# A change to a kernel

A Trainium2 kernel in raw Bass. Each change is traced through the code before it is run; then its result is given, and at the end why.

## The inputs

From the reference program:

~~~python
D_MODEL = 1024
BATCH = 1
SEQ = 256
DEPTH = 2
DEC_BATCH = 8
DEC_SEQ = 1
PAST_LEN = 2048
PAGE_SIZE = 128
N_LAYERS_A = (DEPTH + 1) // 2
N_LAYERS_B = DEPTH // 2
DN_HEADS = 8
DN_DK = 128
DN_DV = 128
DN_QK_W = DN_HEADS * DN_DK
DN_V_W = DN_HEADS * DN_DV
CONV_WIDTH = 4
CONV_CH = 2 * DN_QK_W + DN_V_W
CHUNK = 64
POOL_WINDOWS = (2, 4, 8, 16)
POOL_GROUPS = len(POOL_WINDOWS)
POOL_W = D_MODEL
POOL_GW = POOL_W // POOL_GROUPS
POOL_BUF = max(POOL_WINDOWS) - 1
N_MEM = 256
X_HEADS = 4
X_DH = 128
X_W = X_HEADS * X_DH
D_FF = 2816
N_EXPERTS = 8
TOP_K = 2
D_FF_EXPERT = 3584
A_IN_W = CONV_CH + DN_V_W + 2 * DN_HEADS + X_W
A_MIX_W = DN_V_W + X_W
B_IN_W = POOL_W + X_W
B_MIX_W = POOL_W + X_W
EPS = 1e-6
kernel_name = "hybrid_deltanet_pool_memxattn_decode_step"
_drawn_inputs = setup_inputs
def setup_inputs(seed: int = 0) -> dict:
    key = jax.random.key(seed)
    ks = iter(jax.random.split(key, 40))
    def nrm(shape, scale):
        return jax.random.normal(next(ks), shape, jnp.float32) * scale
    def gain(shape):
        return 1.0 + nrm(shape, 0.1)
    na, nb = N_LAYERS_A, N_LAYERS_B
    return {
        'x_prompt': nrm((BATCH, SEQ, D_MODEL), 1.0),
        'x_sample': nrm((DEC_BATCH, DEC_SEQ, D_MODEL), 1.0),
        'state_dn': nrm((na, DEC_BATCH, DN_HEADS, DN_DK, DN_DV), 0.1),
        'state_dn_conv': nrm((na, DEC_BATCH, CONV_WIDTH - 1, CONV_CH), 1.0),
        'state_pool': nrm((nb, DEC_BATCH, POOL_BUF, POOL_W), 1.0),
        'cache_mem_k': nrm((DEPTH, DEC_BATCH, N_MEM, X_HEADS, X_DH), 1.0),
        'cache_mem_v': nrm((DEPTH, DEC_BATCH, N_MEM, X_HEADS, X_DH), 1.0),
        'mem_prompt': nrm((BATCH, N_MEM, D_MODEL), 1.0),
        'a_norm1': gain((na, D_MODEL)),
        'a_w_in': nrm((na, D_MODEL, A_IN_W), D_MODEL ** -0.5),
        'a_conv_w': nrm((na, CONV_WIDTH, CONV_CH), CONV_WIDTH ** -0.5),
        'a_a_log': jnp.log(jax.random.uniform(next(ks), (na, DN_HEADS), jnp.float32, 1.0, 16.0)),
        'a_dt_bias': -4.0 + nrm((na, DN_HEADS), 0.5),
        'a_o_norm': gain((na, DN_DV)),
        'a_w_out': nrm((na, A_MIX_W, D_MODEL), A_MIX_W ** -0.5),
        'a_norm2': gain((na, D_MODEL)),
        'a_ffn_wi': nrm((na, D_MODEL, 2 * D_FF), D_MODEL ** -0.5),
        'a_ffn_wo': nrm((na, D_FF, D_MODEL), D_FF ** -0.5),
        'b_norm1': gain((nb, D_MODEL)),
        'b_w_in': nrm((nb, D_MODEL, B_IN_W), D_MODEL ** -0.5),
        'b_pool_w': nrm((nb, POOL_GROUPS, POOL_GW, POOL_GW), POOL_GW ** -0.5),
        'b_pool_scale': gain((nb, POOL_W)),
        'b_w_out': nrm((nb, B_MIX_W, D_MODEL), B_MIX_W ** -0.5),
        'b_norm2': gain((nb, D_MODEL)),
        'b_router': nrm((nb, D_MODEL, N_EXPERTS), D_MODEL ** -0.5),
        'b_moe_wi': nrm((nb, N_EXPERTS, D_MODEL, 2 * D_FF_EXPERT), D_MODEL ** -0.5),
        'b_moe_wo': nrm((nb, N_EXPERTS, D_FF_EXPERT, D_MODEL), D_FF_EXPERT ** -0.5),
        'm_norm': gain((DEPTH, D_MODEL)),
        'm_w_k': nrm((DEPTH, D_MODEL, X_W), D_MODEL ** -0.5),
        'm_w_v': nrm((DEPTH, D_MODEL, X_W), D_MODEL ** -0.5),
        'final_norm': gain((D_MODEL,)),
    }
def setup_inputs(seed=0):
    import zlib
    import numpy as np
    out = dict(_drawn_inputs(seed))
    spreads = {}
    factors = {}
    for name, (base, spread) in spreads.items():
        noise = np.random.default_rng([zlib.crc32(name.encode()), seed]).standard_normal(out[name].shape)
        drawn = base * np.exp(spread * noise) if base else spread * noise
        out[name] = __import__('jax').numpy.asarray(drawn.astype(out[name].dtype))
    for name, factor in factors.items():
        out[name] = (out[name] * factor).astype(out[name].dtype)
    return out
~~~

## The kernel

This version passes the check below. Parts that the changes do not touch are left out, as marked.

~~~python
from contextlib import ExitStack
import numpy as np
import concourse.bass as bass
from concourse import mybir
F32 = mybir.dt.float32
F32R = mybir.dt.float32r
I32 = mybir.dt.int32
ALU = mybir.AluOpType
ACT = mybir.ActivationFunctionType
AX = mybir.AxisListType.X
P = 128
D = 1024
KD = D // P
SEQ, NS = 256, 8
T = SEQ + NS
H = 8
NCH = SEQ // P
CW = 4
CT = 24
PRE = CW - 1 + SEQ + CW * NS
ACTW = PRE - (CW - 1)
S0 = SEQ + CW - 1
XH = 4
NM = 256
# ... lines 25 to 28 left out
FT = FF // P
# ... lines 30 to 35 left out
PW = 15
PCOL = PW + SEQ + (PW + 1) * NS
EPS = 1e-6
DCH = 2048
DRAW = 2
DSET = 2
ARENA = DRAW * DCH + DSET * 2 * DCH
WREG = 28672
PERX = 42
NUP, NDOWN = 28, 14
XCH = 2048
XRAW = 7
XSET = 3
# ... lines 49 to 59 stand in the diff
DENSE = [(kind, i) for kind, n, _, _ in KINDS for i in range(n)]
ND = len(DENSE)
AT = {c: n for n, c in enumerate(DENSE)}
WIDTH = {kind: w for kind, _, w, _ in KINDS}
SPLIT = {kind: x for kind, _, _, x in KINDS}
HALVED = [n for n, (kind, _) in enumerate(DENSE) if SPLIT[kind]]
TURN = {n: q for q, n in enumerate(HALVED)}
RUN = {n: ("mkv", "a_in").count(k) or 2 * ("a_out", "wi", "wo", "b_in").count(k) or 3 for n, (k, _) in enumerate(DENSE)}
CHUNKS = {"aout": "a_out", "wo": "wo", "bout": "b_out"}
CIDENT, CTRI, CSTRI, CNEG, CLVL = 0, P, 2 * P, 3 * P, 4 * P
# ... lines 70 to 75 left out
GTAP = 65
GALOG = GTAP + CT * CW
GDT = GALOG + H
GN = GDT + H
def build(nc, ins, outs):
    ctx = ExitStack()
    with ctx:
# ... lines 83 to 87 left out
        gains = sb("gains", GN)
        wba = sb("wba", KD * 16)
        router = sb("router", KD * E)
        ones = sb("ones", P)
        epsc = sb("epsc", 1)
        pick = sb("pick", 63)
# ... lines 94 to 96 left out
        ubuf = sb("ubuf", KD * T)
        base = (nc.sbuf_base + 63) // 64 * 64
        sb("weights", WREG + 32)
        def at(name, off, n, dt):
            return nc.alloc_sbuf_tensor_at(name, [P, n], dt, offset=base + 4 * off)
        ring = at("ring", 0, WREG, F32)
# ... lines 103 to 110 left out
        PP = [ctx.enter_context(nc.psum_tensor(f"PP{i}", [P, 1024], F32)) for i in range(4)]
        def bank(b):
            return PP[b // 2][:, (b % 2) * 512:(b % 2) * 512 + 512]
        ident = consts[:, CIDENT:CIDENT + P]
        tri = consts[:, CTRI:CTRI + P]
# ... lines 116 to 120 left out
        def cut(buf, at, n):
            return buf[:, at:at + n]
        arena = ARENA
        pre = cut(ring, arena, CT * PRE).rearrange("p (m c) -> p m c", m=CT)
# ... lines 125 to 135 left out
        uh = [None, at("uh1", arena + 2 * FT * T, KD * T, F32R)]
        ul = [None, at("ul1", arena + 2 * FT * T + KD * T, KD * T, F32R)]
# ... lines 138 to 147 left out
        gen = gat_("gen", 0, GEN)
        uh[0], ul[0] = gat_("uh0", 1056, KD * T, F32R), gat_("ul0", 8968 + 4688, KD * T, F32R)
# ... lines 150 to 154 left out
        cq = cut(gen, 0, XH * T).rearrange("p (m c) -> p m c", m=XH)
        cat = cut(gen, 1056, 12 * T).rearrange("p (m c) -> p m c", m=12)
        mk = [cut(gen, 4224 + 2048 * i, 1024) for i in range(2)]
        mv = [cut(gen, 5248 + 2048 * i, 1024) for i in range(2)]
        convio = cut(gen, 8320, 648)
        SC = 8968
        SCN = GEN - SC
        memT = cut(gen, 1056, KD * NM).rearrange("p (k t) -> p k t", k=KD)
        sq = cut(gen, SC, KD * T)
        rt = cut(gen, SC + 2112, 264)
# ... lines 165 to 179 stand in the diff
        Tb = [cut(gen, SC, 1024), cut(ubuf, 1024, 1024)]
        Ub = [cut(gen, SC + 1024, 1024), cut(ubuf, 0, 1024)]
        vtok = [cut(gen, SC + 2048, 1024), cut(ring, 1024, 1024)]
        ktail = [cut(gen, SC + 3072, 1024), cut(ring, 3072, 1024)]
# ... lines 184 to 228 left out
        posx = cut(ring, tail + 608, 3)
        cnt8 = cut(ring, tail + 624, 16)
        first, far = (cut(ring, tail + 640 + 24 * i, 24) for i in range(2))
        place = cut(ring, tail + 688, 6)
# ... lines 233 to 238 stand in the diff
        rows = nc.dram_tensor("slot_rows", ((NST + 1) * P, D), F32).ap()
        step_rows = rows.rearrange("(a p) n -> a p n", p=P)
# ... lines 241 to 244 left out
        gx, gax, ge, gl, gg, gb = (cut(small, 48 + 24 * i, 24).rearrange("p (t c) -> p t c", t=3)
                                   for i in range(6))
        gea = cut(small, 192, 8)
        gd = cut(small, 200, 128)
        cG, cnG, cdl, ceG, ctail, ceGl, cbeG = (cut(small, 328 + 16 * i, 16) for i in range(7))
        sgb = cut(small, 440, 128)
# ... lines 251 to 254 left out
        sgt = cut(small, 600, 128)
        cgt = cut(small, 728, 32)
        raw_loaded = [sem(f"raw_loaded{i}") for i in range(XRAW)]
        slot_loaded = [sem(f"slot_loaded{i}") for i in range(DRAW)]
        names = {}
        def s(name):
            if name not in names:
                names[name] = sem(name)
            return names[name]
        block = ctx.enter_context(nc.Block())
# ... lines 265 to 271 stand in the diff
            eng.wait_ge(slot_loaded[n % DRAW], 16 * (n // DRAW + 1))
            return draw[n % DRAW][:, 0:WIDTH[DENSE[n][0]]]
# ... lines 274 to 276 left out
        def dense_high(a, n):
            x, q = arrived(a, n), TURN[n]
            if q >= DSET:
                name, count = read_by(HALVED[q - DSET])
                a.wait_ge(s(name), count)
# ... lines 282 to 293 left out
        def new_state(v, r):
            for g in range(4):
                v.wait_ge(s("sd_outer"), 4 * r + g + 1)
                for q in range(4):
                    n = 16 * r + 4 * q + g
                    sl = state[:, n * P:(n + 1) * P]
                    ins_ = v.scalar_tensor_tensor(out=sl, in0=sl, scalar=sgb[:, n:n + 1], in1=bank(4 + g)[:, q * P:(q + 1) * P],
                                                  op0=ALU.mult, op1=ALU.add)
                ins_.then_inc(s("state_new"), 1)
        @block.sync
        def _(sp):
            sp.dma_start(memT, ins["mem"].rearrange("p (k t) -> p k t", k=KD)).then_inc(s("mem_loaded"), 16)
            sp.dma_start(gains[:, :], ins["gains"]).then_inc(s("gains_loaded"), 16)
            for n, (kind, i) in enumerate(DENSE):
                if n == 2:
                    sp.dma_start(hbuf[:, :], ins["x"]).then_inc(s("x_loaded"), 16)
                    sp.dma_start(consts[:, :], ins["consts"]).then_inc(s("consts_loaded"), 16)
                    sp.dma_start(router[:, :], ins["router"]).then_inc(s("consts_loaded"), 16)
# ... lines 312 to 317 stand in the diff
                        sl = slice(x * DCH, (x + 1) * DCH)
                        sp.dma_start(state[:, sl], ins["state"][x]).then_inc(s("state_loaded"), 16)
                if (kind, i) == ("a_out", 0):
# ... lines 321 to 323 left out
                if (kind, i) == ("b_in", 4):
                    sp.wait_ge(s("wo_mm"), 2 * KD)
                    for x in range(4):
                        sp.dma_start(raw_of(x), ins["kc1"][x]).then_inc(raw_loaded[x], 16)
                if (kind, i) == ("b_out", 0):
                    for x in range(4):
                        sp.wait_ge(s("cache_mm"), 9 + x)
                        sp.dma_start(raw_of(x), ins["vc1"][x] if x else ins["pool"][0]).then_inc(raw_loaded[x], 16)
                if n >= DRAW:
                    old = n - DRAW
                    name, count = ("d_lo", TURN[old] + 1) if SPLIT[DENSE[old][0]] else read_by(old)
# ... lines 335 to 364 left out
            for t in range(3):
                n = P if t < 2 else NS
                sp.wait_ge(s("y_done"), t + 1)
                sp.dma_start(outs["y"][t * P:t * P + n], y1[t][0:n, :]).then_inc(s("y_sent"), 16)
# ... lines 369 to 375 left out
        def _(pool):
            pool.memset(ones[:, :], 1.0).then_inc(s("ones_set"), 1)
            pool.memset(epsc[:, :], EPS).then_inc(s("ones_set"), 1)
            pool.memset(pick[:, 0:31], 0.0).then_inc(s("ones_set"), 1)
# ... lines 380 to 399 stand in the diff
                pool.dma_start(step_rows[i].rearrange("p (j n) -> p j n", j=4), zrow.unsqueeze(1).to_broadcast([P, 4, 256]))\
                    .then_inc(s("rows_zeroed"), 16)
            for i in range(4):
                pool.wait_ge(s("state_new"), 4 * (i + 1))
                pool.dma_start(outs["state"][i], state[:, i * DCH:(i + 1) * DCH]).then_inc(s(f"state_stored{i // 2}"), 16)
            pool.wait_ge(s("S_done"), 2)
            pool.dma_start(outs["S"], Sb).then_inc(s("S_stored"), 16)
            pool.wait_ge(s("S_stored"), 16)
            pool.memset(diag_b, 0.0).then_inc(s("diag_zero"), 1)
            pool.dma_start(poolbuf, ins["poolbuf"]).then_inc(s("poolbuf_loaded"), 16)
# ... lines 410 to 437 left out
        def _(a):
            own = [0]
            def link(ins_):
                own[0] += 1
                ins_.then_inc(s("act_own"), 1)
                a.wait_ge(s("act_own"), own[0])
# ... lines 444 to 458 left out
            def next_high(n):
                q = TURN[n] + DSET
                if q < len(HALVED) and RUN[HALVED[q]] == RUN[n]:
                    dense_high(a, HALVED[q])
# ... lines 463 to 473 left out
            for g in range(16):
# ... lines 475 to 489 left out
                if g == 9:
                    high(uh[0], u, T, range(KD), lambda k: a.wait_ge(s("norm_u"), 2 * KD + k + 1))
# ... lines 492 to 494 left out
            a.wait_ge(s("zeroed"), 1)
# ... lines 496 to 498 left out
            a.activation(gb, gba[:, :, 0:8], ACT.Exp, scale=-1.0).then_inc(s("gate_exp"), 1)
            a.activation(gea, gains[:, GALOG:GALOG + H], ACT.Exp).then_inc(s("gate_exp"), 1)
            a.wait_ge(s("gate_ax"), 1)
            link(a.activation(ge, gax, ACT.Exp, scale=-1.0))
# ... lines 503 to 536 stand in the diff
            def prompt_exp(l, t):
                a.wait_ge(s("att_max"), 3 * l + t + 1)
                for x in range(XH):
                    a.activation(Pr[l][:, t * 1024 + x * NM:t * 1024 + (x + 1) * NM], PP[t][:, x * NM:(x + 1) * NM], ACT.Exp,
                                 bias=anm[:, t * 4 + x:t * 4 + x + 1], scale=P ** -0.5,
                                 accum_out=asum[:, t * 4 + x:t * 4 + x + 1]).then_inc(s("att_exp"), 1)
            def prompt_turned(l, t, src):
                a.wait_ge(s("att_tr"), 3 * l + t + 1)
                a.activation(PrT[l].rearrange("p (n t c) -> p n t c", t=2, c=P)[:, :, t, :],
                             src[:, :].rearrange("p (n c) -> p n c", c=P), ACT.Copy).then_inc(s("att_pt"), 1)
            def sample_exp(l, src):
                a.wait_ge(s("att_max"), 3 * l + 3)
                a.activation(P32[l], src[:, 0:NM], ACT.Exp, bias=anm[:, 0:1], scale=P ** -0.5,
                             accum_out=asum[:, 0:1]).then_inc(s("att_exp"), 1)
            def sample_weights(l, src):
                a.wait_ge(s("att_tr"), 3 * l + 3)
                a.activation(p_diag[l].rearrange("p (m f) -> p m f", m=MT * XH)[:, :, 0:NS * NS:NS + 1],
                             src[:, 0:MT * P].rearrange("p (m r) -> p m r", r=32)[:, :, 0:NS], ACT.Copy).then_inc(s("sat_in"), 1)
# ... lines 555 to 576 stand in the diff
                    a.wait_ge(s("dl_mt"), 1)
                for x in range(H):
                    a.activation(DTb[:, x * P:(x + 1) * P], (MLb[0], Ub[1])[c][:, x * P:(x + 1) * P], ACT.Exp,
                                 bias=cnG[:, c * H + x:c * H + x + 1]).then_inc(s("dl_dt"), 1)
                a.activation(Xb[c], PP[2 * c][:, :], ACT.Exp).then_inc(s("dl_eg"), 1)
# ... lines 582 to 707 left out
            a.wait_ge(s("att_o"), 4)
# ... lines 709 to 712 left out
            for t in range(KD - DSET):
# ... lines 714 to 721 stand in the diff
                    a.wait_ge(s(name), st * n + ((q if q < NUP else q - NUP) + 1))
# ... lines 723 to 727 left out
            a.wait_ge(s("zeroed"), 5)
# ... lines 729 to 735 left out
            a.activation(rr[1], rr[1], ACT.Exp).then_inc(s("gate_exp"), 1)
# ... lines 737 to 775 left out
        def _(v):
            own = [0]
            def link(ins_):
                own[0] += 1
                ins_.then_inc(s("dve_own"), 1)
                v.wait_ge(s("dve_own"), own[0])
# ... lines 782 to 787 left out
            def next_low(n):
                q = TURN[n] + DSET
                if q < len(HALVED) and RUN[HALVED[q]] == RUN[n]:
                    dense_low(v, HALVED[q])
# ... lines 792 to 840 left out
            dg8 = ident[0:NS, 0:NS].unsqueeze(2).to_broadcast([NS, NS, H])
            for i, val in enumerate((gg, gb)):
                v.tensor_tensor(gd[0:NS, 64 * i:64 * i + 64].rearrange("p (b x) -> p b x", x=H),
# ... lines 844 to 891 stand in the diff
                v.tensor_scalar(anm[:, 4 * t:4 * t + 4], amx[:, 4 * t:4 * t + 4], -(P ** -0.5), None, ALU.mult)\
                    .then_inc(s("att_max"), 1)
            def prompt_share(l, t):
                v.wait_ge(s("att_exp"), 9 * l + 4 * t + 4)
                link(v.reciprocal(ars[:, 4 * t:4 * t + 4], asum[:, 4 * t:4 * t + 4]))
                pt = Pr[l][:, 1024 * t:1024 * (t + 1)].rearrange("p (m c) -> p m c", m=XH)
                v.tensor_tensor(pt, pt, ars[:, 4 * t:4 * t + 4].unsqueeze(2).to_broadcast([P, XH, NM]), ALU.mult)\
                    .then_inc(s("att_p"), 1)
            def sample_max(l, src):
                v.wait_ge(s("cache_mm"), 8 * l + 4)
                link(v.reduce_max(amx[:, 0:1], src[:, 0:NM], AX))
                v.tensor_scalar(anm[:, 0:1], amx[:, 0:1], -(P ** -0.5), None, ALU.mult).then_inc(s("att_max"), 1)
            def sample_share(l):
# ... lines 905 to 917 stand in the diff
                return b.rearrange("p (m c) -> p m c", m=H)
            def cols64(m0):
                return act[:, m0:m0 + H, S0:S0 + CW * (NS - 1) + 1:CW].rearrange("p x b -> p b x")
# ... lines 921 to 926 left out
            v.wait_ge(s("conv_state"), 2)
            v.wait_ge(s("att_o"), 2)
# ... lines 929 to 1274 left out
        def _(t_):
# ... lines 1276 to 1287 left out
            def weights(n, nk):
                pe.wait_ge(s("d_lo"), TURN[n] + 1)
                return [x.rearrange("p (k c) -> p k c", k=nk) for x in halves(n)]
            def tile(out, w, col, moving, n, ks, first=True, last=True, ready=None):
                for i, (kw, km) in enumerate(ks):
                    if ready is not None:
                        pe.wait_ge(s("m_lo"), ready(i))
                    mm = split_product(out, [x[:, kw, col:col + P] for x in w],
                                       [x[:, km * n:(km + 1) * n] for x in moving],
                                       first and i == 0, last and i == len(ks) - 1)
                return mm
# ... lines 1299 to 1301 left out
            for g in range(16):
# ... lines 1303 to 1321 left out
                mm.then_inc(s("mkv_mm"), 1)
            pe.wait_ge(s("mem_kv"), 16)
            pe.wait_ge(s("consts_loaded"), 48)
# ... lines 1325 to 1329 left out
                    mm = pe.matmul(bank(1)[0:n, 16 * t:16 * t + 16], u[:, k, t * P:t * P + n], wb[:, k, :],
                                   start=(k == 0), stop=(k == KD - 1))
# ... lines 1332 to 1368 stand in the diff
                                   mk[l][:, x * NM:(x + 1) * NM], start=True, stop=True)
                mm.then_inc(s("att_mm"), 1)
            def turn_shares(l, t, out):
                pe.wait_ge(s("att_p"), 3 * l + t + 1)
                for n in range(XH * MT):
                    mm = pe.transpose(out[:, n * P:(n + 1) * P], Pr[l][:, t * 1024 + n * P:t * 1024 + (n + 1) * P], ident)
                mm.then_inc(s("att_tr"), 1)
            def attended(l):
# ... lines 1377 to 1381 left out
                mm.then_inc(s("att_o"), 1)
            def cached_scores(l, i, w, out):
                for b in range(2 * i, 2 * i + 2):
                    for x in range(XH):
                        at_, n = ((b % 2) * XH + x) * NM, NS if b else 32
                        mm = pe.matmul(out[32 * x:32 * x + n, 0:NM], q_diag[l][:, (x * NS + b) * NS:(x * NS + b) * NS + n],
                                       w[:, at_:at_ + NM], start=(b == 0), stop=(b == NS - 1))
                mm.then_inc(s("cache_mm"), 1)
            def turn_sample(l, out):
                pe.wait_ge(s("att_p"), 3 * l + 3)
                for m in range(MT):
                    mm = pe.transpose(out[:, m * P:(m + 1) * P], P32[l][:, m * P:(m + 1) * P], ident)
                mm.then_inc(s("att_tr"), 1)
            def cached_values(l, i, w, out):
                for b in range(2 * i, 2 * i + 2):
                    for m in range(MT):
                        for x in range(XH):
                            col, n = ((b % 2) * MT + m) * 512 + x * P, NS if b or m else 32
                            at_ = ((m * XH + x) * NS + b) * NS
                            mm = pe.matmul(out[32 * x:32 * x + n, 0:P], p_diag[l][:, at_:at_ + n], w[:, col:col + P],
                                           start=(b == 0 and m == 0), stop=(b == NS - 1 and m == MT - 1))
                mm.then_inc(s("cache_mm"), 1)
# ... lines 1404 to 1424 stand in the diff
                return slice(x * P, (x + 1) * P)
            def grow(c, out):
                for x in range(H):
                    mm = pe.matmul(out[:, head(x)], gg[:, c, x:x + 1].to_broadcast([P, P]), tri, start=True, stop=True)
# ... lines 1429 to 1433 left out
            def brow(c, out):
                for x in range(H):
                    mm = pe.matmul(out[:, head(x)], gb[:, c, x:x + 1].to_broadcast([P, P]), ident, start=True, stop=True)
                mm.then_inc(s("dl_brow"), 1)
            def tokens(c, m0, out):
# ... lines 1439 to 1448 stand in the diff
            tokens(0, 16, PP[1])
            pe.wait_ge(s("dl_neg"), 1)
# ... lines 1451 to 1760 left out
def kernel(**inputs):
# ... lines 1762 to 1767 left out
    def tiles(w, per):
        k, n = w.shape
        return w.reshape(k // P, P, n // per, per).transpose(2, 1, 0, 3).reshape(n // per, P, -1)
# ... lines 1771 to 1774 left out
    w_in = f["a_w_in"][0]
    split = CT * P + H * P
# ... lines 1777 to 1783 left out
    J, I = i[:, None], i[None, :]
# ... lines 1785 to 1790 left out
    gains = np.concatenate([col(f["a_norm1"]), col(f["a_norm2"]), col(f["b_norm1"]), col(f["b_norm2"]),
# ... lines 1792 to 1795 left out
    arrays = {
# ... lines 1797 to 1800 left out
        "gfin": rows(f["final_norm"]),
        "wba": w_in[:, split:split + 16].reshape(KD, P, 16).transpose(1, 0, 2).reshape(P, -1),
# ... lines 1803 to 1809 stand in the diff
        "wi": ffa,
        "wo": f["a_ffn_wo"][0].reshape(2, FT // 2, P, KD, P).transpose(3, 0, 2, 1, 4).reshape(2 * KD, P, -1),
        "b_in": tiles(np.concatenate([f["b_w_in"][0][:, D:]] + [f["b_w_in"][0][:, m * P:(m + 1) * P] for m in POOL_ORDER], axis=1), 256),
# ... lines 1813 to 1823 left out
    ins = {}
    sent = {}
    for name, a in arrays.items():
        a = np.ascontiguousarray(a)
        sent[f"in_{name}"] = a
        ins[name] = nc.dram_tensor(f"in_{name}", a.shape, F32, kind="ExternalInput").ap()
    outs = {n: nc.dram_tensor(f"out_{n}", sh, F32, kind="ExternalOutput").ap() for n, sh in shapes.items()}
# ... lines 1831 to 1834 left out
    S = o["S"].reshape(P, H, P).transpose(1, 0, 2)[None, None]
# ... lines 1836 to 1839 left out
    st = o["state"].reshape(4, P, 16, P).transpose(0, 2, 1, 3).reshape(1, NS, H, P, P)
# ... lines 1841 to 1843 left out
~~~

## The check

Each version is built for the chip and then run in the instruction-level simulator with its race detector on. The run must end, and the outputs must be finite and agree with the reference within bounds. A version can fail by a data race, a semaphore race, a deadlock, NaN or inf, wrong values, a read of memory that it has not written, or a refusal by the build. The simulator fills memory that was never written with NaN and refuses most reads of bytes that still belong to an earlier tile.

## Change 1, to the kernel above

~~~diff
--- before.py
+++ after.py
@@ -49,11 +49,14 @@
 assert PERX % XRAW == 0 and PERX % XSET == 0
 TURNED = {4 * f + 10: f for f in range(FE // 512 - 1)} | {32: FE // 512 - 1}
 NLVL = 7
-KINDS = [("mkv", 8, 2048, True), ("a_in", 18, 2048, True), ("kc0", 4, 2048, False), ("vc0", 4, 2048, False),
+KINDS = [("mkv", 8, 2048, True), ("a_in", 18, 2048, True),
          ("a_out", 8, 12 * P, True), ("wi", 22, 2048, True),
          ("wo", 16, FT // 2 * P, True), ("b_in", 6, 2048, True), ("vc1", 1, 2048, False), ("b_out", 8, 12 * P, True)]
 POOL_ORDER = [6, 7, 4, 5, 2, 3, 0, 1]
-B_BANK = [4, 5, 6, 7] + [6, 7] * 4
+A_BANK = [4, 5, 6, 7] + [6, 7] * 16
+B_BANK = A_BANK[:12]
+AQ, AZ = 4, 28
+EARLIER = [2, 2, 2, 2, 3, 3, 2]
 OUT_BANK = [2, 3, 0, 1, 4, 5, 6, 7]
 OUT_ORDER = [6, 7, 4, 5, 8, 9, 10, 11, 2, 3, 0, 1]
 OUT_NEED = [2, 3, 4, 5, 6, 6, 6, 6, 7, 8, 9, 10]
@@ -165,15 +168,16 @@
         rs = cut(gen, SC + 2376, 264)
         memn = [cut(gen, SC + 2640 + 2048 * i, 2048).rearrange("p (k t) -> p k t", k=KD) for i in range(2)]
         assert 2640 + 4096 <= SCN
-        sqq = cut(gen, SC, 2 * H * ACTW)
-        l2root = cut(gen, SC + 2 * H * ACTW, ACTW)
-        l2inv = cut(gen, SC + (2 * H + 1) * ACTW, ACTW)
-        Pr = [cut(gen, SC, 2048), cut(gen, SC + 3192, 2048)]
-        PrT = [cut(gen, SC + 2048, 2048), cut(ubuf, 0, 2048)]
-        P32 = [cut(gen, SC + 64, 256), cut(gen, SC + 7168, 256)]
-        O32 = [cut(gen, SC + 320, P), cut(gen, SC + 7424, P)]
+        sqq = [cut(gen, SC + ACTW * i, ACTW) for i in range(8)]
+        l2root = cut(gen, SC + 6800, ACTW)
+        l2inv = cut(gen, SC + 6800 + ACTW, ACTW)
+        Pr = [cut(ubuf, 0, 2048), cut(gen, SC + 3192, 2048)]
+        PrT = [cut(gen, SC + 8 * ACTW, 2048), cut(ubuf, 0, 2048)]
+        assert 8 * ACTW + 2048 <= 4688
+        P32 = [cut(ubuf, 64, 256), cut(gen, SC + 7168, 256)]
+        O32 = [cut(ubuf, 320, P), cut(gen, SC + 7424, P)]
         DQ, DP = XH * NS * NS, MT * XH * NS * NS
-        q_diag = [cut(gen, SC + 6400, DQ), cut(gen, SC + 6400, DQ)]
+        q_diag = [cut(gen, SC + 6800 + 2 * ACTW, DQ), cut(gen, SC + 6400, DQ)]
         p_diag = [PrT[0][:, 0:DP], cut(gen, SC + 6400 + DQ, DP)]
         diag_b = cut(gen, SC + 6400, DQ + DP)
         kq_diag = cut(gen, 4224, 2 * DBH * 16)
@@ -233,6 +237,7 @@
         share = cut(ring, tail + 696, 6)
         ysum, yroot, yinv = (cut(ring, tail + 704 + 4 * i, 3) for i in range(3))
         place_i = at("place_i", tail + 720, 6, I32)
+        idle = [cut(ring, o, 2048) for o in (ARENA + CT * (PRE + ACTW), ARENA + CT * PRE + 2 * H * ACTW, ARENA + 2 * H * PRE)]
         zrow = cut(ring, ARENA + CT * (PRE + ACTW) + H * T, 256)
         assert ARENA + CT * (PRE + ACTW) + H * T + 256 <= WREG and ARENA + 2 * FT * T + 2 * KD * T <= ARENA + CT * (PRE + ACTW) + H * T
         NST = ROUNDS * E
@@ -265,7 +270,6 @@
         def read_by(n):
             kind, i = DENSE[n]
             return {"mkv": ("mkv_mm", 2 * (i + 1)), "a_in": ("ain_mm", 2 * (i + 1)),
-                    "kc0": ("cache_mm", i + 1), "vc0": ("cache_mm", i + 5),
                     "a_out": ("aout_mm", i + 1), "wi": ("wi_mm", i + 1), "wo": ("wo_mm", i + 1),
                     "b_in": ("bin_mm", 2 * (i + 1)), "vc1": ("cache_mm", 13), "b_out": ("bout_mm", i + 1)}[kind]
         def arrived(eng, n):
@@ -312,6 +316,28 @@
                     sp.dma_start(wba[:, :], ins["wba"]).then_inc(s("consts_loaded"), 16)
                 if n == 2:
                     sp.dma_start(convio[:, 0:576], ins["convbuf"]).then_inc(s("convbuf_loaded"), 16)
+                def cached(kind_, x, home_):
+                    sp.dma_start(idle[home_], ins[kind_][x]).then_inc(raw_loaded[4 + home_], 16)
+                if (kind, i) == ("a_in", 2):
+                    cached("kc0", 0, 0)
+                    cached("kc0", 1, 1)
+                if (kind, i) == ("a_in", 3):
+                    sp.wait_ge(s("mkv_mm"), 16)
+                    cached("kc0", 2, 2)
+                if (kind, i) == ("a_in", 6):
+                    sp.wait_ge(s("cache_mm"), 1)
+                    cached("kc0", 3, 0)
+                    sp.wait_ge(s("cache_mm"), 2)
+                    cached("vc0", 0, 1)
+                if (kind, i) == ("a_in", 7):
+                    sp.wait_ge(s("cache_mm"), 3)
+                    cached("vc0", 1, 2)
+                if (kind, i) == ("a_in", 8):
+                    sp.wait_ge(s("cache_mm"), 4)
+                    cached("vc0", 2, 0)
+                if (kind, i) == ("a_in", 9):
+                    sp.wait_ge(s("cache_mm"), 5)
+                    cached("vc0", 3, 1)
                 if (kind, i) == ("a_out", 0):
                     sp.wait_ge(s("ain_mm"), 36)
                     for x in range(4):
@@ -380,20 +406,19 @@
             pool.memset(pick[:, 32:63], 0.0).then_inc(s("ones_set"), 1)
             pool.memset(pick[:, 31:32], 1.0).then_inc(s("ones_set"), 1)
             pool.memset(zrow, 0.0).then_inc(s("ones_set"), 1)
+            pool.memset(q_diag[0], 0.0).then_inc(s("diag_zero"), 1)
             def store(dst, src):
                 pool.dma_start(dst, src).then_inc(s("outputs_stored"), 16)
             pool.wait_ge(s("mem_kv"), 16)
             for l in range(2):
                 pool.dma_start(outs["mk"][l], mk[l]).then_inc(s("kv_stored"), 16)
                 pool.dma_start(outs["mv"][l], mv[l]).then_inc(s("kv_stored"), 16)
-            pool.wait_ge(s("conv_state"), 2)
-            store(outs["conv"], convio)
-            pool.wait_ge(s("ain_mm"), 36)
-            pool.memset(q_diag[0], 0.0).then_inc(s("diag_zero"), 1)
             pool.wait_ge(s("att_o"), 1)
             pool.memset(p_diag[0], 0.0).then_inc(s("diag_zero"), 1)
             pool.wait_ge(s("kv_stored"), 64)
             pool.memset(kq_diag, 0.0).then_inc(s("diag_zero"), 1)
+            pool.wait_ge(s("conv_state"), 2)
+            store(outs["conv"], convio)
             pool.wait_ge(s("ones_set"), 6)
             pool.wait_ge(s("state_loaded"), 64)
             for i in range(NST + 1):
@@ -503,34 +528,14 @@
             a.activation(gl, ge, ACT.Ln, bias=ones[:, 0:1]).then_inc(s("gate_exp"), 1)
             a.wait_ge(s("convbuf_loaded"), 16)
             smp = pre[:, :, CW - 1 + SEQ:PRE].rearrange("p m (b j) -> p m b j", j=CW)
-            for b in range(NS):
+            def history(m0, m1):
                 cb = convio[:, 0:576].rearrange("p (m b j) -> p m b j", m=CT, b=NS)
-                a.activation(smp[:, :, b, 0:CW - 1], cb[:, :, b, :], ACT.Copy).then_inc(s("conv_rows"), 1)
+                for b in range(NS):
+                    a.activation(smp[:, m0:m1, b, 0:CW - 1], cb[:, m0:m1, b, :], ACT.Copy).then_inc(s("conv_rows"), 1)
+            history(0, 2 * H)
             def silu_of(m):
                 a.wait_ge(s("conv_done"), m + 1)
                 a.activation(act[:, m, :], act[:, m, :], ACT.Silu).then_inc(s("conv_silu"), 1)
-            for t in range(36):
-                a.wait_ge(s("ain_mm"), t + 1)
-                if t % 2:
-                    next_high(AT["a_in", t // 2])
-                src = bank(t % 8)
-                if t < CT:
-                    a.activation(pre[:, t, CW - 1:CW - 1 + SEQ], src[:, 0:SEQ], ACT.Copy)
-                    a.activation(smp[:, t, :, CW - 1], src[:, SEQ:T], ACT.Copy).then_inc(s("ain_out"), 1)
-                elif t < 32:
-                    a.activation(z[:, t - CT, :], src[:, 0:T], ACT.Silu).then_inc(s("ain_out"), 1)
-                else:
-                    a.activation(cq[:, t - 32, :], src[:, 0:T], ACT.Copy).then_inc(s("ain_out"), 1)
-                if 8 <= t < 32:
-                    silu_of(t - 8)
-                if 0 <= t - 9 < 2 * H:
-                    a.wait_ge(s("conv_silu"), t - 8)
-                    a.activation(sqq[:, (t - 9) * ACTW:(t - 8) * ACTW], act[:, t - 9, :], ACT.Square).then_inc(s("l2_sq"), 1)
-            a.wait_ge(s("l2_mm"), 1)
-            a.activation(l2root, bank(4)[:, 0:ACTW], ACT.Sqrt, bias=epsc[:, 0:1]).then_inc(s("head_rt"), 1)
-            a.wait_ge(s("coef_dif"), 1)
-            for dst, src in ((ceG, cG), (ctail, cdl), (ceGl, cgt[:, 0:16]), (sgb[:, 0:64], sgt[:, 0:64])):
-                a.activation(dst, src, ACT.Exp).then_inc(s("coef_exp"), 1)
             def sample_query(l):
                 a.activation(q_diag[l].rearrange("p (x f) -> p x f", x=XH)[:, :, 0:NS * NS:NS + 1], cq[:, :, SEQ:T], ACT.Copy)\
                     .then_inc(s("sat_in"), 1)
@@ -555,22 +560,60 @@
             def sample_out(l, src):
                 a.wait_ge(s("cache_mm"), 8 * l + 8)
                 a.activation(O32[l], src[:, 0:P], ACT.Copy).then_inc(s("sat_in"), 1)
-            a.wait_ge(s("diag_zero"), 1)
-            a.wait_ge(s("ain_out"), 36)
-            sample_query(0)
-            for t in range(2):
-                prompt_exp(0, t)
-            for t in range(2):
-                prompt_turned(0, t, PP[2 + t])
-            a.wait_ge(s("att_o"), 1)
-            a.activation(cat[:, H:H + XH, 0:SEQ], PP[0][:, :].rearrange("p (m c) -> p m c", m=XH), ACT.Copy).then_inc(s("att_cat"), 1)
-            sample_exp(0, bank(1))
-            a.wait_ge(s("diag_zero"), 2)
-            sample_weights(0, bank(2))
-            sample_out(0, bank(3))
-            a.wait_ge(s("att_o"), 2)
-            a.activation(cat[:, H:H + XH, SEQ:T], bank(0)[:, 0:P].rearrange("p (x r) -> p x r", r=32)[:, :, 0:NS], ACT.Copy)\
-                .then_inc(s("att_cat"), 1)
+            def a_evict(t):
+                a.wait_ge(s("ain_mm"), t + 1)
+                src = bank(A_BANK[t])
+                if t < AQ:
+                    a.activation(cq[:, t, :], src[:, 0:T], ACT.Copy).then_inc(s("ain_out"), 1)
+                elif t < AZ:
+                    if t == AQ + 2 * H:
+                        a.wait_ge(s("cache_mm"), 6)
+                        history(2 * H, CT)
+                    a.activation(pre[:, t - AQ, CW - 1:CW - 1 + SEQ], src[:, 0:SEQ], ACT.Copy)
+                    a.activation(smp[:, t - AQ, :, CW - 1], src[:, SEQ:T], ACT.Copy).then_inc(s("ain_out"), 1)
+                else:
+                    if t == AZ:
+                        a.wait_ge(s("cache_mm"), 7)
+                    a.activation(z[:, t - AZ, :], src[:, 0:T], ACT.Silu).then_inc(s("ain_out"), 1)
+            for t in range(36):
+                a_evict(t)
+                if t % 2:
+                    next_high(AT["a_in", t // 2])
+                if t == 3:
+                    a.wait_ge(s("diag_zero"), 1)
+                    a.wait_ge(s("ain_out"), AQ)
+                    sample_query(0)
+                if t in (4, 5):
+                    prompt_exp(0, t - 4)
+                if t in (6, 7):
+                    prompt_turned(0, t - 6, PP[t - 6])
+                if t == 9:
+                    a.wait_ge(s("att_o"), 1)
+                    a.activation(cat[:, H:H + XH, 0:SEQ], PP[0][:, :].rearrange("p (m c) -> p m c", m=XH), ACT.Copy)\
+                        .then_inc(s("att_cat"), 1)
+                    sample_exp(0, bank(4))
+                if t == 11:
+                    a.wait_ge(s("diag_zero"), 2)
+                    sample_weights(0, bank(5))
+                if t == 16:
+                    sample_out(0, bank(4))
+                if t == 17:
+                    a.wait_ge(s("att_o"), 2)
+                    a.activation(cat[:, H:H + XH, SEQ:T], bank(5)[:, 0:P].rearrange("p (x r) -> p x r", r=32)[:, :, 0:NS],
+                                 ACT.Copy).then_inc(s("att_cat"), 1)
+                if 8 <= t < 8 + CT:
+                    silu_of(t - 8)
+                if 0 <= t - 9 < 2 * H:
+                    a.wait_ge(s("conv_silu"), t - 8)
+                    if t - 9 >= 8:
+                        a.wait_ge(s("l2_mm"), (t - 17) // 4 + 1)
+                    a.activation(sqq[(t - 9) % 8], act[:, t - 9, :], ACT.Square).then_inc(s("l2_sq"), 1)
+                if t == 26:
+                    a.wait_ge(s("l2_mm"), 4)
+                    a.activation(l2root, bank(3)[:, 0:ACTW], ACT.Sqrt, bias=epsc[:, 0:1]).then_inc(s("head_rt"), 1)
+            a.wait_ge(s("coef_dif"), 1)
+            for dst, src in ((ceG, cG), (ctail, cdl), (ceGl, cgt[:, 0:16]), (sgb[:, 0:64], sgt[:, 0:64])):
+                a.activation(dst, src, ACT.Exp).then_inc(s("coef_exp"), 1)
             for c in range(NCH):
                 a.wait_ge(s("dl_neg"), c + 1)
                 if c:
@@ -714,8 +757,8 @@
                 next_high(AT["b_out", t])
             norm(4, h, T, lambda k: a.wait_ge(s("h_new"), 2 * KD + k + 1), 1.0 / D, sqb=fsq, rtb=frt)
             def halve(c, st, again=0):
-                before = 2 if c % XRAW < 4 else 0
-                a.wait_ge(raw_loaded[c % XRAW], st * (16 * PERX // XRAW) + 16 * (PERX // XRAW * again + c // XRAW + 1 + before))
+                count = PERX // XRAW * again + c // XRAW + 1 + EARLIER[c % XRAW]
+                a.wait_ge(raw_loaded[c % XRAW], st * (16 * PERX // XRAW) + 16 * count)
                 q = c + PERX * again - XSET
                 if q >= 0:
                     name, n = ("up_mm", NUP) if q < NUP else ("down_mm", NDOWN)
@@ -844,48 +887,9 @@
                                 val[0:NS, 2, :].unsqueeze(1).to_broadcast([NS, NS, H]), dg8, ALU.mult)\
                     .then_inc(s("gate_done"), 1)
             v.wait_ge(s("mkv_mm"), 16)
-            v.memset(pre[:, :, 0:CW - 1], 0.0).then_inc(s("zeroed"), 1)
+            v.memset(pre[:, 0:2 * H, 0:CW - 1], 0.0).then_inc(s("zeroed"), 1)
             v.wait_ge(s("conv_rows"), NS)
             v.wait_ge(s("zeroed"), 2)
-            for c in range(18):
-                next_low(AT["a_in", c])
-                g = c - 1
-                if not 0 <= g < CT // 2:
-                    continue
-                v.wait_ge(s("ain_out"), 2 * g + 2)
-                for j in range(CW):
-                    for m in range(2 * g, 2 * g + 2):
-                        tap = gains[:, GTAP + m * CW + j:GTAP + m * CW + j + 1]
-                        if j:
-                            v.wait_ge(s("conv_tap"), 6 * g + 2 * (j - 1) + m - 2 * g + 1)
-                        ins_ = v.tensor_scalar(act[:, m, :], pre[:, m, 0:ACTW], tap, None, ALU.mult) if j == 0 else \
-                            v.scalar_tensor_tensor(out=act[:, m, :], in0=pre[:, m, j:j + ACTW], scalar=tap,
-                                                   in1=act[:, m, :], op0=ALU.mult, op1=ALU.add)
-                        ins_.then_inc(s("conv_tap") if j < CW - 1 else s("conv_done"), 1)
-            cio = convio.rearrange("p (m c) -> p m c", m=CT)
-            smp = pre[:, :, CW - 1 + SEQ:PRE].rearrange("p m (b j) -> p m b j", j=CW)
-            v.tensor_copy(cio[:, :, 0:3], pre[:, :, SEQ:SEQ + 3]).then_inc(s("conv_state"), 1)
-            for b in range(NS):
-                ins_ = v.tensor_copy(cio[:, :, 3 + 3 * b:6 + 3 * b], smp[:, :, b, 1:CW])
-            ins_.then_inc(s("conv_state"), 1)
-            v.wait_ge(s("head_rt"), 1)
-            v.reciprocal(l2inv, l2root).then_inc(s("head_inv"), 1)
-            def l2_scale():
-                for x in range(2 * H):
-                    v.wait_ge(s("l2_mm"), x + 2)
-                    v.scalar_tensor_tensor(out=act[:, x, :], in0=act[:, x, :], scalar=P ** -0.5 if x < H else 1.0,
-                                           in1=bank(4 + x % 4)[:, 0:ACTW], op0=ALU.mult, op1=ALU.mult).then_inc(s("l2_done"), 1)
-            v.wait_ge(s("coef_mm"), 1)
-            link(v.tensor_copy(cG, bank(5)[:, 0:16]))
-            v.tensor_copy(cgt[:, 0:16], bank(5)[:, 16:32])
-            link(v.tensor_copy(sgt, bank(5)[:, 32:160]))
-            v.tensor_scalar(cnG, cG, -1.0, None, ALU.mult)
-            v.tensor_copy(sgb[:, 64:128], sgt[:, 64:128])
-            link(v.tensor_tensor(cdl, cgt[:, 0:16], cG, ALU.subtract))
-            v.tensor_copy(cgt[:, 16:32], cG).then_inc(s("coef_dif"), 1)
-            v.wait_ge(s("coef_exp"), 4)
-            gbp = gb[:, 0:2, :].rearrange("p t c -> p (t c)")
-            v.tensor_tensor(cbeG, ceG, gbp, ALU.mult)
             def prompt_max(l, t):
                 v.wait_ge(s("att_mm"), 2 * l + t + 1)
                 link(v.reduce_max(amx[:, 4 * t:4 * t + 4], PP[t][:, :].rearrange("p (m c) -> p m c", m=XH), AX))
@@ -905,13 +909,63 @@
                 v.wait_ge(s("att_exp"), 9 * l + 9)
                 link(v.reciprocal(ars[:, 0:1], asum[:, 0:1]))
                 v.tensor_scalar(P32[l], P32[l], ars[:, 0:1], None, ALU.mult).then_inc(s("att_p"), 1)
-            for t in range(2):
-                prompt_max(0, t)
-            l2_scale()
-            for t in range(2):
-                prompt_share(0, t)
-            sample_max(0, bank(1))
-            sample_share(0)
+            def convolved(g):
+                v.wait_ge(s("ain_out"), AQ + 2 * g + 2)
+                if g == H:
+                    v.wait_ge(s("cache_mm"), 8)
+                    v.wait_ge(s("conv_rows"), 2 * NS)
+                    link(v.memset(pre[:, 2 * H:CT, 0:CW - 1], 0.0))
+                for j in range(CW):
+                    for m in range(2 * g, 2 * g + 2):
+                        tap = gains[:, GTAP + m * CW + j:GTAP + m * CW + j + 1]
+                        if j:
+                            v.wait_ge(s("conv_tap"), 6 * g + 2 * (j - 1) + m - 2 * g + 1)
+                        ins_ = v.tensor_scalar(act[:, m, :], pre[:, m, 0:ACTW], tap, None, ALU.mult) if j == 0 else \
+                            v.scalar_tensor_tensor(out=act[:, m, :], in0=pre[:, m, j:j + ACTW], scalar=tap,
+                                                   in1=act[:, m, :], op0=ALU.mult, op1=ALU.add)
+                        ins_.then_inc(s("conv_tap") if j < CW - 1 else s("conv_done"), 1)
+            def l2_scale(x0, x1):
+                for x in range(x0, x1):
+                    v.wait_ge(s("l2_mm"), x + 5)
+                    v.scalar_tensor_tensor(out=act[:, x, :], in0=act[:, x, :], scalar=P ** -0.5 if x < H else 1.0,
+                                           in1=bank(x % 4)[:, 0:ACTW], op0=ALU.mult, op1=ALU.mult).then_inc(s("l2_done"), 1)
+            for c in range(16):
+                next_low(AT["a_in", c])
+                if c == 1:
+                    prompt_max(0, 0)
+                    prompt_share(0, 0)
+                    prompt_max(0, 1)
+                if c == 2:
+                    prompt_share(0, 1)
+                if c == 4:
+                    sample_max(0, bank(4))
+                    sample_share(0)
+                if c == 13:
+                    v.wait_ge(s("head_rt"), 1)
+                    v.reciprocal(l2inv, l2root).then_inc(s("head_inv"), 1)
+                if 2 <= c < 2 + CT // 2:
+                    convolved(c - 2)
+                if c == 14:
+                    l2_scale(0, H)
+                if c == 15:
+                    l2_scale(H, 2 * H)
+            cio = convio.rearrange("p (m c) -> p m c", m=CT)
+            smp = pre[:, :, CW - 1 + SEQ:PRE].rearrange("p m (b j) -> p m b j", j=CW)
+            v.tensor_copy(cio[:, :, 0:3], pre[:, :, SEQ:SEQ + 3]).then_inc(s("conv_state"), 1)
+            for b in range(NS):
+                ins_ = v.tensor_copy(cio[:, :, 3 + 3 * b:6 + 3 * b], smp[:, :, b, 1:CW])
+            ins_.then_inc(s("conv_state"), 1)
+            v.wait_ge(s("coef_mm"), 1)
+            link(v.tensor_copy(cG, bank(5)[:, 0:16]))
+            v.tensor_copy(cgt[:, 0:16], bank(5)[:, 16:32])
+            link(v.tensor_copy(sgt, bank(5)[:, 32:160]))
+            v.tensor_scalar(cnG, cG, -1.0, None, ALU.mult)
+            v.tensor_copy(sgb[:, 64:128], sgt[:, 64:128])
+            link(v.tensor_tensor(cdl, cgt[:, 0:16], cG, ALU.subtract))
+            v.tensor_copy(cgt[:, 16:32], cG).then_inc(s("coef_dif"), 1)
+            v.wait_ge(s("coef_exp"), 4)
+            gbp = gb[:, 0:2, :].rearrange("p t c -> p (t c)")
+            v.tensor_tensor(cbeG, ceG, gbp, ALU.mult)
             def per_head(c, coef):
                 return coef[:, c * H:(c + 1) * H].unsqueeze(2).to_broadcast([P, H, P])
             def heads(b):
@@ -1332,37 +1386,6 @@
             mm.then_inc(s("ba_mm"), 1)
             pe.wait_ge(s("gba_out"), 2)
             pe.wait_ge(s("m_lo"), 3 * KD)
-            for t in range(36):
-                w = weights(AT["a_in", t // 2], KD)
-                if t >= 8:
-                    pe.wait_ge(s("ain_out"), t - 7)
-                tile(bank(t % 8)[:, 0:T], w, (t % 2) * P, (uh[0], ul[0]), T, square).then_inc(s("ain_mm"), 1)
-            pe.wait_ge(s("ain_out"), 36)
-            pe.wait_ge(s("l2_sq"), 2 * H)
-            pe.wait_ge(s("ones_set"), 5)
-            for x in range(2 * H):
-                j, r = x % 4, x // 4
-                mm = pe.matmul(bank(4)[32 * j:32 * j + 32, 0:ACTW], pick[:, 31 - r:63 - r], sqq[:, x * ACTW:(x + 1) * ACTW],
-                               start=(r == 0), stop=(r == 2 * H // 4 - 1))
-            mm.then_inc(s("l2_mm"), 1)
-            pe.wait_ge(s("consts_loaded"), 48)
-            pe.wait_ge(s("gate_done"), 2)
-            gp = gg[:, 0:2, :].rearrange("p t c -> p (t c)")
-            pe.matmul(bank(5)[:, 0:16], tri, gp, start=True, stop=True)
-            pe.matmul(bank(5)[:, 16:32], ones[:, :], gp, start=True, stop=True)
-            pe.matmul(bank(5)[:, 32:160], ones[0:NS, :], gd[0:NS, :], start=True, stop=True).then_inc(s("coef_mm"), 1)
-            def row_to_all(out, rows, x):
-                at_ = 32 * (x % 4)
-                return pe.matmul(out, ident[at_:at_ + 32, at_ + x // 4:at_ + x // 4 + 1].to_broadcast([32, P]),
-                                 rows[at_:at_ + 32, :], start=True, stop=True)
-            def l2_rows():
-                pe.wait_ge(s("head_inv"), 1)
-                pe.wait_ge(s("coef_dif"), 1)
-                for x in range(2 * H):
-                    if x >= 4:
-                        pe.wait_ge(s("l2_done"), x - 3)
-                    row_to_all(bank(4 + x % 4)[:, 0:ACTW], l2inv, x).then_inc(s("l2_mm"), 1)
-                pe.wait_ge(s("l2_done"), 2 * H)
             def scores(l, t):
                 for x in range(XH):
                     mm = pe.matmul(PP[t][:, x * NM:(x + 1) * NM], cq[:, x, t * P:(t + 1) * P],
@@ -1404,21 +1427,86 @@
             def turn_out(l, out):
                 pe.wait_ge(s("sat_in"), 3 * l + 3)
                 pe.transpose(out[:, 0:P], O32[l], ident).then_inc(s("att_o"), 1)
-            for t in range(2):
-                scores(0, t)
-            l2_rows()
-            for t in range(2):
-                turn_shares(0, t, PP[2 + t])
+            def a_tile(t):
+                w = weights(AT["a_in", t // 2], KD)
+                if t >= 4:
+                    pe.wait_ge(s("ain_out"), t - 1)
+                tile(bank(A_BANK[t])[:, 0:T], w, (t % 2) * P, (uh[0], ul[0]), T, square).then_inc(s("ain_mm"), 1)
+            def from_idle(x, count):
+                pe.wait_ge(raw_loaded[4 + x], 16 * count)
+                return idle[x]
+            def row_to_all(out, rows, x):
+                at_ = 32 * (x % 4)
+                return pe.matmul(out, ident[at_:at_ + 32, at_ + x // 4:at_ + x // 4 + 1].to_broadcast([32, P]),
+                                 rows[at_:at_ + 32, :], start=True, stop=True)
+            def l2_sums(r):
+                pe.wait_ge(s("l2_sq"), 4 * r + 4)
+                for j in range(4):
+                    mm = pe.matmul(bank(3)[32 * j:32 * j + 32, 0:ACTW], pick[:, 31 - r:63 - r], sqq[(4 * r + j) % 8],
+                                   start=(r == 0), stop=(r == 2 * H // 4 - 1))
+                mm.then_inc(s("l2_mm"), 1)
+            def l2_rows(r):
+                for x in range(4 * r, 4 * r + 4):
+                    if x >= 4:
+                        pe.wait_ge(s("l2_done"), x - 3)
+                    row_to_all(bank(x % 4)[:, 0:ACTW], l2inv, x).then_inc(s("l2_mm"), 1)
+            for t in range(5):
+                a_tile(t)
+            pe.wait_ge(s("ain_out"), AQ)
+            scores(0, 0)
+            a_tile(5)
+            scores(0, 1)
+            a_tile(6)
+            pe.wait_ge(s("sat_in"), 1)
+            cached_scores(0, 0, from_idle(0, 1), bank(4))
+            cached_scores(0, 1, from_idle(1, 1), bank(4))
+            turn_shares(0, 0, PP[0])
+            a_tile(7)
+            cached_scores(0, 2, from_idle(2, 1), bank(4))
+            turn_shares(0, 1, PP[1])
+            a_tile(8)
+            cached_scores(0, 3, from_idle(0, 2), bank(4))
             attended(0)
-            pe.wait_ge(s("att_cat"), 1)
-            pe.wait_ge(s("sat_in"), 1)
-            for i in range(4):
-                cached_scores(0, i, arrived(pe, AT["kc0", i]), bank(1))
-            turn_sample(0, bank(2))
+            a_tile(9)
+            a_tile(10)
+            turn_sample(0, bank(5))
+            a_tile(11)
+            a_tile(12)
             pe.wait_ge(s("sat_in"), 2)
-            for i in range(4):
-                cached_values(0, i, arrived(pe, AT["vc0", i]), bank(3))
-            turn_out(0, bank(0))
+            cached_values(0, 0, from_idle(1, 2), bank(4))
+            a_tile(13)
+            cached_values(0, 1, from_idle(2, 2), bank(4))
+            pe.wait_ge(s("ones_set"), 5)
+            l2_sums(0)
+            a_tile(14)
+            cached_values(0, 2, from_idle(0, 3), bank(4))
+            a_tile(15)
+            cached_values(0, 3, from_idle(1, 3), bank(4))
+            a_tile(16)
+            turn_out(0, bank(5))
+            a_tile(17)
+            l2_sums(1)
+            for t in range(18, 22):
+                a_tile(t)
+            l2_sums(2)
+            for t in range(22, 26):
+                a_tile(t)
+            l2_sums(3)
+            for t in range(26, 28):
+                a_tile(t)
+            pe.wait_ge(s("gate_done"), 2)
+            pe.wait_ge(s("att_cat"), 2)
+            gp = gg[:, 0:2, :].rearrange("p t c -> p (t c)")
+            pe.matmul(bank(5)[:, 0:16], tri, gp, start=True, stop=True)
+            pe.matmul(bank(5)[:, 16:32], ones[:, :], gp, start=True, stop=True)
+            pe.matmul(bank(5)[:, 32:160], ones[0:NS, :], gd[0:NS, :], start=True, stop=True).then_inc(s("coef_mm"), 1)
+            a_tile(28)
+            pe.wait_ge(s("head_inv"), 1)
+            for r in range(4):
+                l2_rows(r)
+                a_tile(29 + r)
+            for t in range(33, 36):
+                a_tile(t)
             def cols(c):
                 return slice(c * P, (c + 1) * P)
             def head(x):
@@ -1439,10 +1527,12 @@
                 for x in range(H):
                     mm = pe.transpose(out[:, head(x)], act[:, m0 + x, cols(c)], ident)
                 mm.then_inc(s("dl_tok"), 1)
-            pe.wait_ge(s("att_cat"), 2)
+            pe.wait_ge(s("l2_done"), 2 * H)
             grow(0, PP[0])
             gram(0, 0, PP[1])
+            pe.wait_ge(s("coef_dif"), 1)
             gram(0, 8, PP[2])
+            pe.wait_ge(s("ain_out"), 36)
             brow(0, PP[3])
             pe.wait_ge(s("conv_silu"), 24)
             pe.wait_ge(s("dl_pt"), 1)
@@ -1803,7 +1893,7 @@
         "router": f["b_router"][0].reshape(KD, P, E).transpose(1, 0, 2).reshape(P, -1),
         "convbuf": f["state_dn_conv"][0].reshape(NS, CW - 1, CT, P).transpose(3, 2, 0, 1).reshape(P, -1),
         "poolbuf": f["state_pool"][0].reshape(NS, PW, KD, P).transpose(3, 2, 0, 1).reshape(P, -1),
-        "a_in": tiles(np.concatenate([w_in[:, :split], w_in[:, split + 16:]], axis=1), 256),
+        "a_in": tiles(np.concatenate([w_in[:, split + 16:], w_in[:, :split]], axis=1), 256),
         "mkv": np.concatenate([tiles(f[n][l], 256) for l in range(2) for n in ("m_w_k", "m_w_v")]),
         "state": f["state_dn"][0].reshape(4, 16, P, P).transpose(0, 2, 1, 3).reshape(4, P, -1),
         "a_out": tiles(f["a_w_out"][0], P),
~~~

### Trace

1. Hunks in order.
   - KINDS drops kc0/vc0. A_BANK, AQ, AZ and EARLIER are new.
   - sqq becomes 8 buffers. l2root, l2inv, Pr[0], PrT[0], P32[0], O32[0] and q_diag[0] move.
   - Three `idle` homes lie over z, act and pre. read_by shrinks. SP loads the caches into idle on raw_loaded[4..6].
   - Pool memsets q_diag[0] early and stores convio later.
   - ACT interleaves attention, conv, l2 and eviction. `halve` uses EARLIER.
   - DVE and PE are interleaved likewise. L2 sums go to bank 3 and rows to banks 0-3. Delta waits change. a_in columns are reordered.

2. Column order. The query block is 512 columns, so tiles 0-3; then 24 conv tiles 4-27; then 8 z tiles 28-35. AQ=4 and AZ=28 agree, and `cq[:, t, :]`, `pre[:, t - AQ]` and `z[:, t - AZ]` match.

3. Tile banks. Tiles 0-3 use 4,5,6,7, then 6,7 alternate. Tile 4 (bank 6) needs tile 2 evicted: `ain_out >= t - 1` = 3. Tile 5 needs 4, tile 20 needs 19 (tile 18 out), tile 35 needs 34. Each equals the index of the previous user plus one.

4. Do idle homes overlap live data? ARENA=12288, PRE=291, ACTW=288.
   - idle[0] = 26184..28232, at z's place; zrow starts at 28296, so no overlap.
   - idle[1] = 23880..25928, inside act 16-23 (23880..26184).
   - idle[2] = 16944..18992, inside pre 16-23 (16944..19272).
   - Last readers: idle 0 by cached_values(0,2), cache_mm 7; idle 1 by values 3, cache_mm 8; idle 2 by values 1, cache_mm 6.
   - Next writers: z after `cache_mm, 7`; act 16 after `cache_mm, 8` at g == H; history and pre 16 after `cache_mm, 6` at t == 20. All meet.
   - What lay at homes 0 and 1 in the mkv phase is left out; only home 2 waits `mkv_mm, 16`.

5. Loads. Home 0 takes kc0[0], kc0[3], vc0[2]; home 1 kc0[1], vc0[0], vc0[3]; home 2 kc0[2], vc0[1]. PE asks (0,1),(1,1),(2,1),(0,2),(1,2),(2,2),(0,3),(1,3), the right chunks. Each reload waits for the PE reader's cache_mm, and that PE had waited the previous full 16, so no home has two DMAs in flight. The totals 3,3,2 equal EARLIER[4:7]; homes 0-3 keep two each (kc1, then vc1/pool).

6. Can SP block weights that PE needs? At a_in 6 it waits cache_mm 2, reached after tile 6 (chunk 3). At a_in 7, cache_mm 3 comes after tile 7. At a_in 8, cache_mm 4 follows tile 8 (chunk 4). At a_in 9, cache_mm 5 follows tile 12 (chunk 6). All those chunks are issued earlier. No cycle.

7. Early cycle between PE, ACT and DVE. PE scores(0,0) follows tile 4; DVE at c=1 takes max 0; ACT at t=4 does exp after `att_max, 1`; DVE shares on att_exp 4. Tile 5 needs chunk 2, whose low half was made at c=0. PE scores(0,1), DVE max 1, ACT t=5 exp. ACT t=5 runs next_high before exp, so DVE's low of chunk 4 can finish at c=2. ACT t=6 waits att_tr 1, issued after tile 6 and the first two cached scores; q_diag came at t=3. ACT t=7 waits att_tr 2, which needs att_p 2, before convolved(0). Runs through.

8. Sample path. cache_mm 4 follows tile 8. DVE c=4 needs the high half from ACT t=9, thus tile 9; attended(0) before it needs only the t=6,7 copies. ACT t=9 does sample_exp after DVE's att_max 3; DVE share gives att_p 3; turn_sample follows tile 10; ACT t=11 sample_weights; PE waits sat_in 2 after tile 12. sample_out at t=16 waits cache_mm 8, issued before tile 16. turn_out waits sat_in 3 after tile 16, ACT t=17 waits att_o 2. All reachable.

9. PSUM reuse. PP[0] takes turned shares after att_p 1, hence after exp. attended's wait is left out; its operand PrT comes from the copy that empties PP[0] and PP[1]. Bank 4 scores follow `ain_out, AQ`; values restart it after sat_in 2, past sample_exp. Bank 5: transposed weights read before sat_in 2, output after sat_in 3, coef after `att_cat, 2`. A start clears bank × quadrant as the Trainium skill's "PSUM — Partial Sum Buffer" says; the x groups sit in separate quadrants and the interleaved tiles use banks 6,7, so no open sum is cleared.

10. SBUF moves. Pr[0], 2048 words, sits in ubuf (2112), where u was. The readers of u are ACT itself, DVE lows (m_lo 3*KD waited by PE) and the ba matmuls, all before ain_mm 5. PrT[0] = SC+2304..4352, under ul0 at SC+4688..6800; l2root and l2inv reach SC+7376, q_diag[0] SC+7632. cat 8-11 is gen 3168..4224, past uh0 (1056..3168). P32[0] overwrites Pr[0] after att_tr 2. GEN's value is left out: whether SC+7632 = 16600 fits, against 16520 for O32[1], cannot be totalled. The early q_diag memset misses memn, which ends at SC+6736.

11. L2 ring. m=8 at t=17 waits l2_mm 1, m=12 at t=21 waits 2, m=15 at t=24 waits 2; sqq[m%8]'s old reader is sum (m-8)//4, so right. Sums: r=0 after tile 13 needs l2_sq 4 (t=12); r=1 after 17 needs 8 (t=16); r=2 after 21 needs 12 (t=20); r=3 after 25 needs 16 (t=24). silu at t=2k needs DVE c=k-2, whose high half came at ACT t=2k-3. At t=24 that is c=10, which waits cache_mm 8 and conv_rows 16, both past.

12. Row phase. The root at t=26 precedes head_inv at c=13; PE asks after tile 28 (chunk 14, low at c=12). Rows 0-3 fill banks 0-3, then tile 29. DVE c=14 needs ACT t=29, then scales 0-7 on l2_mm 5.. = x+5. Suspicion: row 12 waits l2_done 9, but scale 8 is at c=15, behind the high half of ACT t=31. Tile 31 is issued before l2_rows(3), so it arrives. Row 8 needs only 5. Loop c stops at 15, making chunk 17; the next kind has another RUN, so nothing is lost.

13. Conv boundary. pre 0-15 is zeroed early and 16-23 at g == 8 through link; history runs twice for 16 conv_rows. cio overwrites convio after both. Pool's store follows conv_state.

14. Delta start. PP[0]/PP[1] follow l2_done 16, PP[2] follows coef_dif, PP[3] follows ain_out 36. act 0-15 is finished. diag_zero order 1,2,3 holds, with p_diag after att_o 1.

15. Weighing. No wait is unreachable and no overlap unordered in the printed lines. The riskiest new access is act 16 over idle[1], closed by `v.wait_ge(s("cache_mm"), 8)`. The remaining risk is in GEN and in the early-phase contents of homes 0 and 1. The forecast is a pass.

Verdict before the run: it passes the check (chance of passing: 80 in 100).

### Result

The version passed the check. It also gave the right result on a Trainium2 chip.

## Why change 1 passed

A near version failed with a data race:

~~~text
RaceCondition: Single-core race (core 0)
WRITE(ring_49) without proper synchronization with prior op WRITE(ring_49) that updates raw_loaded6 to 16, but this WRITE only waited on raw_loaded6 >= 0. The prior op is SDMA packets on HWDGE queue of SP (qSPDynamicHW) engines 0,1,2,3,4,5,6,7,8,9,10,11,12,13,14,15 (#20 on engine 0).
Prior Instruction I-116 :  SP DMACopy wait:S[mkv_mm]>=16 out=[dt.float32@ring_49_set+16944:[[28672, 128], [1, 2048]]] in=[dt.float32@in_kc0_set+524288:[[2048, 128], [1, 2048]]] queue=qSPDynamicHW mode=Copy oob_is_err=True cce_op=AluOpType.bypass single_packet=False ant_dge_precooked=True  update:S[raw_loaded6]+=16
[cut]
~~~

From that version to this one:

~~~diff
--- before.py
+++ after.py
@@ -529,7 +529,9 @@
             a.wait_ge(s("convbuf_loaded"), 16)
             smp = pre[:, :, CW - 1 + SEQ:PRE].rearrange("p m (b j) -> p m b j", j=CW)
-            for b in range(NS):
+            def history(m0, m1):
                 cb = convio[:, 0:576].rearrange("p (m b j) -> p m b j", m=CT, b=NS)
-                a.activation(smp[:, :, b, 0:CW - 1], cb[:, :, b, :], ACT.Copy).then_inc(s("conv_rows"), 1)
+                for b in range(NS):
+                    a.activation(smp[:, m0:m1, b, 0:CW - 1], cb[:, m0:m1, b, :], ACT.Copy).then_inc(s("conv_rows"), 1)
+            history(0, 2 * H)
             def silu_of(m):
                 a.wait_ge(s("conv_done"), m + 1)
@@ -567,4 +569,5 @@
                     if t == AQ + 2 * H:
                         a.wait_ge(s("cache_mm"), 6)
+                        history(2 * H, CT)
                     a.activation(pre[:, t - AQ, CW - 1:CW - 1 + SEQ], src[:, 0:SEQ], ACT.Copy)
                     a.activation(smp[:, t - AQ, :, CW - 1], src[:, SEQ:T], ACT.Copy).then_inc(s("ain_out"), 1)
@@ -885,5 +888,5 @@
                     .then_inc(s("gate_done"), 1)
             v.wait_ge(s("mkv_mm"), 16)
-            v.memset(pre[:, :, 0:CW - 1], 0.0).then_inc(s("zeroed"), 1)
+            v.memset(pre[:, 0:2 * H, 0:CW - 1], 0.0).then_inc(s("zeroed"), 1)
             v.wait_ge(s("conv_rows"), NS)
             v.wait_ge(s("zeroed"), 2)
@@ -911,4 +914,6 @@
                 if g == H:
                     v.wait_ge(s("cache_mm"), 8)
+                    v.wait_ge(s("conv_rows"), 2 * NS)
+                    link(v.memset(pre[:, 2 * H:CT, 0:CW - 1], 0.0))
                 for j in range(CW):
                     for m in range(2 * g, 2 * g + 2):
~~~

`idle[2]` starts at `ARENA + 2 * H * PRE` = 12288 + 4656 = 16944 and ends at 18992, inside pre blocks 16 to 23 (16944 to 19272). SP loads `kc0` chunk 2 there after `mkv_mm` 16, and `vc0` chunk 1 later.

The near version still wrote the history columns of all 24 blocks at the start on ACT, and zeroed the three lead columns of all 24 on DVE after the same `mkv_mm` 16. Neither waited for raw_loaded6. Its message names the load (I-116, offset 16944, source 524288 = chunk 2) and a second write that "only waited on raw_loaded6 >= 0". The second writer is cut off, so it is likely the history copy or the memset.

This version restricts the early writes with `history(0, 2 * H)` and `pre[:, 0:2 * H, 0:CW - 1]`. The upper blocks are written after `a.wait_ge(s("cache_mm"), 6)` on ACT, and after `cache_mm` 8 and `conv_rows` 16 on DVE. `cache_mm` 6 follows `cached_values(0, 1, from_idle(2, 2), bank(4))`, whose PE wait covers the second load.

The deciding rule comes from the message: a write over a DMA's destination must be ordered behind its completion. The Trainium skill's "DMA: Bandwidth & Descriptors" agrees that only the full increment means landed data.

The trace in hindsight. The forecast was right. Step 4 decided it, by placing home 2 over pre 16-23 and tying "history and pre 16" to `cache_mm` 6; step 13 added the split memset and both history runs. Step 15 named act 16 over idle[1] as the riskiest access; the near version broke at idle[2], which steps 4 and 13 had closed. Steps 4, 9 and 10 rested on left-out lines: the mkv-phase contents of homes 0 and 1, the wait in `attended`, and GEN against SC + 7632 = 16600. The pass settles the fit in GEN and shows no fault from the other two in the simulator; the chip run gave the right result.

To carry over. When a DMA is given a home inside a buffer thought idle, list every early writer of that range, including small padding memsets and history copies that sweep all blocks, and find for each the wait that puts it behind the last reader of the loaded data, or the wait that puts the load behind it and its readers.
